# Layer normalisation over a hand-synchronised ring: first tile's load split over two queues, its store split in three, and the critical section closed explicitly

A Trainium2 kernel in Tile, reviewed for correctness before it was run.

## The reference

~~~python
import numpy as np
def setup_inputs():
    batch, seq, dim = 32, 512, 1024
    return {
        "x": np.random.randn(batch, seq, dim).astype(np.float32),
        "eps": 1e-5,
    }
def reference(x: np.ndarray, eps: float) -> np.ndarray:
    mean = np.mean(x, axis=-1, keepdims=True)
    var = np.var(x, axis=-1, keepdims=True)
    return ((x - mean) / np.sqrt(var + eps)).astype(np.float32)
import numpy as _np_drawn
_drawn = setup_inputs
def setup_inputs():
    _np_drawn.random.seed(194170406)
    return _drawn()
~~~

## The kernel before

This version passed the check below.

~~~python
from contextlib import ExitStack
import concourse.bass as bass
import concourse.tile as tile
from concourse import bass_utils, mybir
from concourse._compat import with_exitstack
TILES = (8,) * 15 + (6, 2)
SLOT, SLOTS = 8, 6
FIRST, TURNS = 3, 2
BESIDE = ()
@with_exitstack
def kernel_body(
    ctx: ExitStack,
    tc: tile.TileContext,
    x: bass.AP,
    eps: bass.AP,
    out: bass.AP,
):
    nc = tc.nc
    P = nc.NUM_PARTITIONS
    eps_val = float(eps) if not isinstance(eps, bass.AP) else 1e-5
    x2 = x.flatten_outer_dims()
    o2 = out.flatten_outer_dims()
    N, D = x2.shape
    BN_MAX = nc.vector.BN_STATS_FMAX
    NSUB = D // BN_MAX
    H = 2 * NSUB
    assert sum(TILES) * P == N
    fdt = mybir.dt.float32
    AF = mybir.ActivationFunctionType
    ALU = mybir.AluOpType
    def sbuf(name, shape):
        return ctx.enter_context(nc.sbuf_tensor(name, shape, fdt))
    plan, row = [], 0
    for K in TILES:
        plan.append((K, row, row % (SLOT * SLOTS)))
        row += K
    ctx.enter_context(tc.tile_critical(no_gpsimd_drain=True))
    ring = sbuf("ring", [P, SLOT * SLOTS, D])
    stats = sbuf("stats", [P, SLOT * SLOTS, NSUB, 6])
    half = sbuf("half", [P, SLOT, 2])
    dev = sbuf("dev", [P, SLOT, H])
    ss, nmean, std, rstd, nmr = (
        sbuf(n, [P, SLOT * SLOTS]) for n in ("ss", "nmean", "std", "rstd", "nmr")
    )
    eps_t = sbuf("eps_t", [P, 1])
    def places(name):
        out = [nc.alloc_semaphore(f"{name}_{t}") for t in range(FIRST + SLOTS)]
        for t in range(len(out), len(plan)):
            looped = t < FIRST + TURNS * SLOTS
            out.append(out[t - SLOTS] if looped else nc.alloc_semaphore(f"{name}_{t}"))
        return out
    def sixteens(sems, t):
        return 16 * sum(1 for s in sems[: t + 1] if s.num == sems[t].num)
    landed, rooted, stored = places("landed"), places("rooted"), places("stored")
    taken, inverse, pool, act = map(
        nc.alloc_semaphore, ("taken", "inverse", "pool", "act")
    )
    def rows_of(a, row, K):
        return a[row * P : (row + K) * P].rearrange("(p k) d -> p k d", p=P)
    def load(engine, t):
        K, row, at = plan[t]
        return engine.dma_start(
            out=ring[:, at : at + K, :], in_=rows_of(x2, row, K)
        ).then_inc(landed[t], 16)
    owner = {}
    for t, (K, row, at) in enumerate(plan):
        gone = sorted({owner[r] for r in range(at, at + K) if r in owner})
        owner.update((r, t) for r in range(at, at + K))
        if t in BESIDE:
            assert not gone
            load(nc.scalar, t)
            continue
        for g in gone[:-1]:
            nc.sync.wait_ge(stored[g], sixteens(stored, g))
        dma = load(nc.sync, t)
        if gone:
            dma._wait_ge(stored[gone[-1]], sixteens(stored, gone[-1]))
    def vector(t, arrived, turn):
        K, row, at = plan[t]
        for k in range(K):
            for s in range(NSUB):
                i = nc.vector.bn_stats(
                    out=stats[:, at + k, s, :],
                    in_=ring[:, at + k, s * BN_MAX : (s + 1) * BN_MAX],
                )
                if k == 0 and s == 0:
                    i._wait_ge(landed[t], arrived)
        i.then_inc(taken, 1)
        nc.vector.reciprocal(
            out=rstd[:, at : at + K], in_=std[:, at : at + K]
        )._wait_ge(rooted[t], turn).then_inc(inverse, 1)
    nc.vector.memset(eps_t[:], eps_val)
    for t in range(FIRST):
        vector(t, 16, 1)
    turn = nc.vector.alloc_register("turn")
    nc.vector.reg_mov(turn, 1)
    nc.vector.addr_align(128, max_nops=0)
    with nc.vector.Fori(16, 16 * TURNS + 1, 16) as arrived:
        for t in range(FIRST, FIRST + SLOTS):
            vector(t, nc.vector.lower_val(arrived), turn)
        nc.vector.reg_add(turn, turn, 1)
    for t in range(FIRST + TURNS * SLOTS, len(plan)):
        vector(t, 16, 1)
    npool, summed, ready = 0, [], []
    def gp(i, sem, value):
        nonlocal npool
        i._wait_ge(sem, value).then_inc(pool, 1)
        npool += 1
        return pool, npool
    g = nc.gpsimd
    for t, (K, row, at) in enumerate(plan):
        parts = stats[:, at : at + K].rearrange("p g s (h c) -> p g (s h) c", h=2)
        mean4, m2 = parts[:, :, :, 1], parts[:, :, :, 2]
        nm, d, h = nmean[:, at : at + K], dev[:, :K], half[:, :K]
        n = gp(
            g.tensor_tensor(out=h, in0=mean4[:, :, 0:2], in1=mean4[:, :, 2:4], op=ALU.add),
            taken,
            t + 1,
        )
        n = gp(g.tensor_tensor(out=nm, in0=h[:, :, 0], in1=h[:, :, 1], op=ALU.add), *n)
        n = gp(
            g.tensor_scalar(out=nm, in0=nm, scalar1=-1.0 / H, scalar2=None, op0=ALU.mult),
            *n,
        )
        n = gp(
            g.tensor_tensor(
                out=d, in0=mean4, in1=nm.unsqueeze(2).to_broadcast([P, K, H]), op=ALU.add
            ),
            *n,
        )
        n = gp(g.tensor_mul(out=d, in0=d, in1=d), *n)
        n = gp(
            g.tensor_scalar(
                out=d, in0=d, scalar1=float(D // H), scalar2=None, op0=ALU.mult
            ),
            *n,
        )
        n = gp(g.tensor_tensor(out=d, in0=d, in1=m2, op=ALU.add), *n)
        n = gp(g.tensor_tensor(out=h, in0=d[:, :, 0:2], in1=d[:, :, 2:4], op=ALU.add), *n)
        summed.append(
            gp(
                g.tensor_tensor(
                    out=ss[:, at : at + K], in0=h[:, :, 0], in1=h[:, :, 1], op=ALU.add
                ),
                *n,
            )
        )
        ready.append(
            gp(
                g.tensor_mul(
                    out=nmr[:, at : at + K], in0=nm, in1=rstd[:, at : at + K]
                ),
                inverse,
                t + 1,
            )
        )
    for t, (K, row, at) in enumerate(plan):
        nc.scalar.activation(
            out=std[:, at : at + K],
            in_=ss[:, at : at + K],
            func=AF.Sqrt,
            bias=eps_t[:],
            scale=1.0 / D,
        )._wait_ge(*summed[t]).then_inc(rooted[t], 1)
        for k in range(at, at + K):
            i = nc.scalar.activation(
                out=ring[:, k, :],
                in_=ring[:, k, :],
                func=AF.Identity,
                bias=nmr[:, k : k + 1],
                scale=rstd[:, k : k + 1],
            ).then_inc(act, 1)
            if k == at:
                i._wait_ge(*ready[t])
        nc.scalar.dma_start(
            out=rows_of(o2, row, K), in_=ring[:, at : at + K, :]
        )._wait_ge(act, row + K).then_inc(stored[t], 16)
    for t in range(len(plan)):
        if t in owner.values():
            nc.sync.wait_ge(stored[t], sixteens(stored, t))
_INS = ['x', 'eps']
_OUTS = [((32, 512, 1024), 'float32')]
_NUMBERS = {'eps': 1e-05}
def kernel(**inputs):
    import numpy as _np
    import concourse.bacc as _bacc
    import concourse.tile as _tile
    from concourse import mybir as _mybir
    from concourse.bass_utils import run_bass_kernel_spmd as _run
    nc = _bacc.Bacc("TRN2", target_bir_lowering=False, num_devices=1)
    arrays, args = {}, []
    for name in _INS:
        if name in _NUMBERS:
            args.append(_NUMBERS[name])
            continue
        a = _np.ascontiguousarray(inputs[name])
        if a.dtype.kind in "iu":
            a = a.astype(_np.int64)
        arrays[f"in_{name}_dram"] = a
        args.append(nc.dram_tensor(f"in_{name}_dram", a.shape, _mybir.dt.from_np(a.dtype), kind="ExternalInput").ap())
    for i, (shape, dtype) in enumerate(_OUTS):
        dt = _mybir.dt.from_np(_np.dtype(dtype))
        args.append(nc.dram_tensor(f"out_{i}_dram", shape, dt, kind="ExternalOutput").ap())
    with _tile.TileContext(nc) as tc:
        kernel_body(tc, *args)
    r = _run(nc, [arrays], core_ids=[0])
    got = tuple(r.results[0][f"out_{i}_dram"] for i in range(len(_OUTS)))
    return got[0]
~~~

## The change

The change shortens the start of the pipeline. Tile 0 is loaded as two four-row halves on the sync and scalar queues, so that VectorE can begin statistics once the first half is in. The normalised tile 0 is stored in parts of two, two and four rows, so that output traffic starts before all eight activations are done. The critical section is now held in its own `ExitStack` and closed at the end of the body, while the SBUF tensors stay with `ctx`.

~~~diff
--- before.py
+++ after.py
@@ -5,9 +5,9 @@
 from concourse._compat import with_exitstack
 TILES = (8,) * 15 + (6, 2)
 SLOT, SLOTS = 8, 6
 FIRST, TURNS = 3, 2
-BESIDE = ()
+HALVES, PARTS = (4, 4), (2, 2, 4)
 @with_exitstack
 def kernel_body(
     ctx: ExitStack,
     tc: tile.TileContext,
@@ -33,9 +33,10 @@
     plan, row = [], 0
     for K in TILES:
         plan.append((K, row, row % (SLOT * SLOTS)))
         row += K
-    ctx.enter_context(tc.tile_critical(no_gpsimd_drain=True))
+    section = ExitStack()
+    section.enter_context(tc.tile_critical(no_gpsimd_drain=True))
     ring = sbuf("ring", [P, SLOT * SLOTS, D])
     stats = sbuf("stats", [P, SLOT * SLOTS, NSUB, 6])
     half = sbuf("half", [P, SLOT, 2])
     dev = sbuf("dev", [P, SLOT, H])
@@ -49,31 +50,36 @@
             looped = t < FIRST + TURNS * SLOTS
             out.append(out[t - SLOTS] if looped else nc.alloc_semaphore(f"{name}_{t}"))
         return out
     def sixteens(sems, t):
+        if sems is stored and t == 0:
+            return 16 * len(PARTS)
         return 16 * sum(1 for s in sems[: t + 1] if s.num == sems[t].num)
     landed, rooted, stored = places("landed"), places("rooted"), places("stored")
     taken, inverse, pool, act = map(
         nc.alloc_semaphore, ("taken", "inverse", "pool", "act")
     )
     def rows_of(a, row, K):
         return a[row * P : (row + K) * P].rearrange("(p k) d -> p k d", p=P)
-    def load(engine, t):
-        K, row, at = plan[t]
-        return engine.dma_start(
+    later = nc.alloc_semaphore("landed_later")
+    K, row, at = plan[0]
+    first = 0
+    for n, engine, sem in zip(HALVES, (nc.sync, nc.scalar), (landed[0], later)):
+        engine.dma_start(
+            out=ring[:, at + first : at + first + n, :],
+            in_=rows_of(x2, row, K)[:, first : first + n, :],
+        ).then_inc(sem, 16)
+        first += n
+    assert first == K
+    owner = {r: 0 for r in range(K)}
+    for t, (K, row, at) in list(enumerate(plan))[1:]:
+        gone = sorted({owner[r] for r in range(at, at + K) if r in owner})
+        owner.update((r, t) for r in range(at, at + K))
+        for g in gone[:-1]:
+            nc.sync.wait_ge(stored[g], sixteens(stored, g))
+        dma = nc.sync.dma_start(
             out=ring[:, at : at + K, :], in_=rows_of(x2, row, K)
         ).then_inc(landed[t], 16)
-    owner = {}
-    for t, (K, row, at) in enumerate(plan):
-        gone = sorted({owner[r] for r in range(at, at + K) if r in owner})
-        owner.update((r, t) for r in range(at, at + K))
-        if t in BESIDE:
-            assert not gone
-            load(nc.scalar, t)
-            continue
-        for g in gone[:-1]:
-            nc.sync.wait_ge(stored[g], sixteens(stored, g))
-        dma = load(nc.sync, t)
         if gone:
             dma._wait_ge(stored[gone[-1]], sixteens(stored, gone[-1]))
     def vector(t, arrived, turn):
         K, row, at = plan[t]
@@ -84,8 +90,10 @@
                     in_=ring[:, at + k, s * BN_MAX : (s + 1) * BN_MAX],
                 )
                 if k == 0 and s == 0:
                     i._wait_ge(landed[t], arrived)
+                if t == 0 and k == HALVES[0] and s == 0:
+                    i._wait_ge(later, 16)
         i.then_inc(taken, 1)
         nc.vector.reciprocal(
             out=rstd[:, at : at + K], in_=std[:, at : at + K]
         )._wait_ge(rooted[t], turn).then_inc(inverse, 1)
@@ -161,8 +169,10 @@
             func=AF.Sqrt,
             bias=eps_t[:],
             scale=1.0 / D,
         )._wait_ge(*summed[t]).then_inc(rooted[t], 1)
+        parts = PARTS if t == 0 else (K,)
+        ends = [sum(parts[: i + 1]) for i in range(len(parts))]
         for k in range(at, at + K):
             i = nc.scalar.activation(
                 out=ring[:, k, :],
                 in_=ring[:, k, :],
@@ -171,14 +181,18 @@
                 scale=rstd[:, k : k + 1],
             ).then_inc(act, 1)
             if k == at:
                 i._wait_ge(*ready[t])
-        nc.scalar.dma_start(
-            out=rows_of(o2, row, K), in_=ring[:, at : at + K, :]
-        )._wait_ge(act, row + K).then_inc(stored[t], 16)
+            if k - at + 1 in ends:
+                n = parts[ends.index(k - at + 1)]
+                a = k + 1 - n
+                nc.scalar.dma_start(
+                    out=rows_of(o2, row, K)[:, a - at : a - at + n, :], in_=ring[:, a : a + n, :]
+                )._wait_ge(act, row + k - at + 1).then_inc(stored[t], 16)
     for t in range(len(plan)):
         if t in owner.values():
             nc.sync.wait_ge(stored[t], sixteens(stored, t))
+    section.close()
 _INS = ['x', 'eps']
 _OUTS = [((32, 512, 1024), 'float32')]
 _NUMBERS = {'eps': 1e-05}
 def kernel(**inputs):
~~~

## The check

The check is the build for the chip, then a run in the instruction-level simulator with its race detector on. The run must end, and the outputs must be finite and agree with the reference within bounds. The ways it can end:

A. it passes
B. a data race: two accesses to the same memory (SBUF, PSUM or DRAM) that nothing orders, a PSUM bank conflict among them
C. a semaphore race: a wait that different increments can meet, or an increment or clear that is not ordered with a wait and can change what the wait sees
D. deadlock or hang: instructions wait on each other for ever, whether the build finds the cycle, the simulator stops, or the run times out
E. NaN or inf turns up in an output or on the way
F. wrong values: finite, but they differ from the reference by more than the check allows
G. a read of memory that was never written or still holds another tile's data, or an access out of bounds
H. the build refuses the kernel: no space, an operand or instruction that the hardware rules do not allow, or a check of the builder such as low-precision accumulation
I. the chip stops the program with an error

## The review, before the run

**Split load of tile 0.** The halves write `ring[:, 0:4]` and `ring[:, 4:8]`, which are disjoint. `first` moves the source slice by the same amount, and `assert first == K` closes the cover.
- The first half raises `landed[0]`, which belongs to tile 0 alone: `places` only reuses semaphores for t = 9..14, taking those of 3..8.
- The second half raises the new `later`, which has a single producer.
- VectorE waits for `landed[0]` at k=0, s=0 and for `later` at k=4, s=0. These are different instructions, and the second comes before any read of row 4.
- `vector(0, …)` runs once, outside the `Fori`, so `later` needs 16 only once.

**ScalarE overwriting rows 4..7 in place.** ScalarE never waits on `later` itself. The chain is `later` → bn_stats → `taken` → the Pool chain → `summed[0]` → Sqrt → `rooted[0]` → reciprocal → `inverse` → `ready[0]`. The last bn_stats raises `taken` after both halves have been waited for, so the in-place activation is ordered after both loads. The scalar-queue load has no wait and is issued first on that engine, so it cannot block.

**Split store of tile 0.** `ends` is [2, 4, 8].
- At k=1, n=2 and a=0. At k=3, n=2 and a=2. At k=7, n=4 and a=4. Rows 0..7 are covered once, and the DRAM slice `a - at` agrees.
- The waits on `act` are 2, 4 and 8. `act` rises by one per activation, and the later activations follow the DMA in ScalarE's program order.
- Activations on rows 2 and up touch none of the bytes that the first store is reading.
- For t ≥ 1, `parts` is `(K,)`. The single store covers the old range, and its wait `row + k - at + 1` equals `row + K`.

**`stored[0]`.** This place deserves most care, because three DMAs can be in flight on one semaphore. By the Trainium skill's "DMA: Bandwidth & Descriptors", a partial count on a shared semaphore does not say which transfer has landed. Here no partial count is waited for. `sixteens` returns 16·3 = 48, the sum of every increment it ever receives, and tile 6 (`at` = 0, `gone` = [0]) waits for 48. Its load therefore follows all three reads of `ring[:, 0:8]`. With 16 or 32 there would have been a race.

**Other ring reuse.** `owner` starts as rows 0..7 → 0, and the loop resumes at t=1, so it equals the old map. Tiles 15 and 16 (`at` 24 and 30) both wait for `stored[9]` at 32. `stored[9]` is `stored[3]`, with one store each from tiles 3 and 9. The final owners are 10..16, and sync waits for each of their stores. Earlier stores were waited for before their rows were reloaded.

**Loop and registers.** VectorE's instruction count is unchanged. `arrived` takes 16 and 32, `turn` takes 1 and 2, and these match two loads and two Sqrt increments per looped semaphore.

**Names.** `n`, `a`, `parts`, `first`, `K`, `row` and `at` are reused, but each is reassigned before its next use. `BESIDE` and `load` have no remaining users.

**Space.** The ring takes 192 KiB per partition and `stats` about 2.3 KiB. The small tensors add under 2 KiB, and none has grown. There are 33 + 4 + 1 = 38 semaphores.

**Least trust: `section.close()`.** Earlier, `ctx` unwound the SBUF tensors first and then left the critical section. Now the section closes while the tensors are still allocated, and they are freed on return. All instructions, the final sync waits included, are still issued inside the section. The tensors still unwind in reverse order among themselves. Holding memory longer cannot create reuse, so only an unseen builder rule could object.

**Numerics.** The arithmetic is untouched, and every stats element is written before Pool reads it.

Chances: A 92%, B 2%, C 2%, D 1%, E 0.3%, F 0.7%, G 0.5%, H 1%, I 0.5%.

Forecast: A

## The result

The version passed the check.

## An earlier try

An earlier version of this change deadlocked:

~~~text
DeadlockException: Deadlock detected!
  line 218, in kernel: with _tile.TileContext(nc) as tc:
~~~

From that version to this one:

~~~diff
--- before.py
+++ after.py
@@ -188,10 +188,10 @@
                 nc.scalar.dma_start(
                     out=rows_of(o2, row, K)[:, a - at : a - at + n, :], in_=ring[:, a : a + n, :]
                 )._wait_ge(act, row + k - at + 1).then_inc(stored[t], 16)
-    section.close()
     for t in range(len(plan)):
         if t in owner.values():
             nc.sync.wait_ge(stored[t], sixteens(stored, t))
+    section.close()
 _INS = ['x', 'eps']
 _OUTS = [((32, 512, 1024), 'float32')]
 _NUMBERS = {'eps': 1e-05}
~~~

## Which parts matter

Each of these was run through the same check:

- the change without its part at lines 175 to 181 (from `nc.scalar.dma_start(`) of the kernel before: was refused by the build ("AssertionError: critical section critical_55_: `body_exit_bbs` is unset: the section is still open (its body has not exited, or it raised) /   line 214, in kernel: with _tile.TileContext(nc) as tc:")

## Why

**Where the section ends.** This is the one place the runs decide. In the passing version the last statements are the `nc.sync.wait_ge(stored[t], sixteens(stored, t))` loop and then `section.close()`. The earlier try differed only in having `section.close()` above that loop, and it ended in `DeadlockException: Deadlock detected!` at `with _tile.TileContext(nc) as tc:`.

In code order of that try, the holders come first: the loads on sync, and the scalar stores that raise `stored[t]`. The close follows, and the waiters on sync come last. Kept in that order, the code shows nothing that would stop the waits from being met. A likely reading is that outside the section the scheduler placed these bare waits itself. They name no tile, so nothing visible ties them behind the section. If sync meets one before its loads, the loads never issue, no store follows, and the wait never ends. The message names no instruction, so this mechanism is an inference. That moving the close cures it is shown.

**That the section is closed at all.** Leaving out the part at lines 175 to 181 removes the split store and `section.close()` together. The build refused it: "`body_exit_bbs` is unset: the section is still open". So the close must happen before the `TileContext` exits; previously `ctx` did it on return. That run says nothing about the split store, because the build stopped first.

**Split load.** `landed[0]` covers rows 0 to 3 and `later` covers rows 4 to 7. VectorE waits for the second with `if t == 0 and k == HALVES[0] and s == 0:`, before it reads row 4. `taken` rises only after the tile's last `bn_stats`, so Pool, the square root, the reciprocal and the in-place activations all come after both halves. Without the `later` wait, `bn_stats` could read rows 4 to 7 before they land (not run).

**Split store.** `ends` is [2, 4, 8]. The stores take ring rows 0–1, 2–3 and 4–7, and wait for `act` at 2, 4 and 8. Activations still running touch other rows.

**The count on `stored[0]`.** Three DMAs add 16 each. `sixteens` returns `16 * len(PARTS)`, which is 48, and tile 6 waits for that before reloading rows 0 to 7. Without the special case the wait would be 16, and the reload could overwrite rows that a store is still reading (not run). A single store with the 48 kept would leave tile 6's load waiting for ever (not run).

**The rest of the ring.** `owner` starts with rows 0 to 7 owned by tile 0 and the loop resumes at t=1, so the old reuse map is kept. Tiles 15 and 16 wait for `stored[9]` at 32, counting tiles 3 and 9. The final owners are tiles 10 to 16.

**Not settled.** No run isolates the split load, the split store, the `later` wait or the special count. They rest on the code and on the pass of the whole. No run shown measures time.

## On a chip

No chip run is shown, so neither correctness on silicon nor a gain from the early parts is established. The Trainium skill's "DMA: Bandwidth & Descriptors" says DMAs issued from different engines share the same 16 DMA engines, so loading half of tile 0 from the scalar queue may save only issue time. That page asks for waits on full counts, which 16 and 48 are. It also advises one semaphore per transfer in flight; the three stores share `stored[0]`, so there it is the wait for the whole total that matters.

## The review in hindsight

The forecast was right, and the review gave least trust to the place that had actually failed once, `section.close()`. The sentence that decides it is "All instructions, the final sync waits included, are still issued inside the section": the earlier try broke exactly that and deadlocked.

There is one gap, though not an error for this version. The review weighed the close mainly as a question of how long memory stays allocated, and ended with "only an unseen builder rule could object". It did not work out what waits on hand-allocated semaphores would do outside the section. In the earlier try the position of that line gave a deadlock rather than a space or reuse fault.

The count of 48 on `stored[0]`, the separate `later` semaphore and the ring reuse were worked with numbers. Nothing in the runs contradicts them.

## What to carry to other kernels

When a hand-synchronised critical section gets an explicit end, check that every instruction relying on its hand-made semaphores, trailing waits included, is issued before that end. Here moving the close from above the final waits to below them turned a deadlock into a pass. Check also that the section is closed before the enclosing context exits, since the build refuses one left open. When one DMA is split into several on one semaphore, check that the waiter asks for the sum of all their increments and that no later transfer can add to that semaphore before the wait is met, because a partial count does not say which bytes have landed.
